# A change to a kernel

A Trainium2 kernel in Tile for eight cores. Each change is traced through the code before it is run; then its result is given, and at the end why.

## The inputs

From the reference program:

~~~python
D_MODEL = 2048
BATCH = 1
SEQ = 128
DEPTH = 2
DEC_BATCH = 1
DEC_SEQ = 512
PAST_LEN = 128
GRID_W = 64
N_HEADS = 16
N_KV_HEADS = 4
HEAD_DIM = 128
GROUP = N_HEADS // N_KV_HEADS
BRANCH = N_HEADS * HEAD_DIM
KV_W = N_KV_HEADS * HEAD_DIM
PROJ_W = 2 * BRANCH + 2 * KV_W
N_MIXERS = 2
N_WINDOW_LAYERS = (DEPTH + 1) // 2
WINDOW = 128
Q_BLOCK = 128
ROPE_THETA = 10000.0
EPS = 1e-6
NEG_INF = -1e30
kernel_name = "hybrid_dit_prefix_window_axial_gqa_step"
_drawn_inputs = setup_float32
def setup_float32(seed: int = 0) -> dict:
    key = jax.random.key(0)
    ks = jax.random.split(key, 14)
    f32 = jnp.float32
    cache_shape = (DEC_BATCH, DEPTH, PAST_LEN, N_KV_HEADS, HEAD_DIM)
    return {
        "x_prompt": jax.random.normal(ks[0], (BATCH, SEQ, D_MODEL), f32),
        "x_sample": jax.random.normal(ks[1], (DEC_BATCH, DEC_SEQ, D_MODEL), f32),
        "c": jax.random.normal(ks[2], (DEC_BATCH, D_MODEL), f32),
        "cache_k": jax.random.normal(ks[3], cache_shape, f32),
        "cache_v": jax.random.normal(ks[4], cache_shape, f32),
        "c_ctx": jax.random.normal(ks[5], (D_MODEL,), f32),
        "norm_g": 1.0 + 0.02 * jax.random.normal(ks[6], (DEPTH, D_MODEL), f32),
        "w_mod": 0.5 * D_MODEL ** -0.5 * jax.random.normal(ks[7], (DEPTH, D_MODEL, 3 * D_MODEL), f32),
        "b_mod": 0.02 * jax.random.normal(ks[8], (DEPTH, 3 * D_MODEL), f32),
        "w_in": D_MODEL ** -0.5 * jax.random.normal(ks[9], (DEPTH, D_MODEL, PROJ_W), f32),
        "q_norm_g": 1.0 + 0.02 * jax.random.normal(ks[10], (DEPTH, HEAD_DIM), f32),
        "k_norm_g": 1.0 + 0.02 * jax.random.normal(ks[11], (DEPTH, HEAD_DIM), f32),
        "sinks": jax.random.normal(ks[12], (N_WINDOW_LAYERS, N_HEADS), f32),
        "w_out": BRANCH ** -0.5 * jax.random.normal(ks[13], (DEPTH, BRANCH, D_MODEL), f32),
    }
def setup_float32(seed=0):
    import zlib
    import numpy as np
    out = dict(_drawn_inputs(seed))
    spreads = {}
    factors = {'cache_k': 5.351,
     'cache_v': 4.281,
     'norm_g': 2.9,
     'q_norm_g': 8.0,
     'k_norm_g': 2.82,
     'sinks': 8.0}
    for name, (base, spread) in spreads.items():
        noise = np.random.default_rng([zlib.crc32(name.encode()), seed]).standard_normal(out[name].shape)
        drawn = base * np.exp(spread * noise) if base else spread * noise
        out[name] = __import__('jax').numpy.asarray(drawn.astype(out[name].dtype))
    for name, factor in factors.items():
        out[name] = (out[name] * factor).astype(out[name].dtype)
    return out
def setup_inputs():
    return {k: jnp.asarray(v).astype(jnp.bfloat16) for k, v in setup_float32(0).items()}
~~~

## The kernel

This version passes the check below.

~~~python
import math
import numpy as np
import ml_dtypes
from concourse import mybir
import concourse.bass as bass
from concourse.libnrt import logical_to_physical_core_id
from concourse.replica_groups import get_dma_mask_from_physical
AF = mybir.ActivationFunctionType
ALU = mybir.AluOpType
AX = mybir.AxisListType
BF = mybir.dt.bfloat16
F32 = mybir.dt.float32
HF = mybir.dt.float16
P = 128
NC8 = 8
KT = 16
NCH = 5
EPS = 1e-6
NEG = -1e30
def input_shard_spec():
    r8 = ("core_a", "core_b", "hbm")
    r4 = ("core_a", "core_b")
    return {
        "x_prompt": (None, None, r8),
        "x_sample": (None, None, r8),
        "norm_g": (None, r8),
        "sinks": (None, r8),
        "cache_k": (None, None, None, r4, None),
        "cache_v": (None, None, None, r4, None),
        "w_out": (None, None, r8),
    }
def _consts():
    row = np.repeat(np.arange(8), 64).astype(np.float32)
    col = np.tile(np.arange(64), 8).astype(np.float32)
    inv = (np.float32(10000.0) ** (-np.arange(32, dtype=np.float32) / np.float32(32))).astype(np.float32)
    rang, cang = row[:, None] * inv, col[:, None] * inv
    t = np.zeros((P, 3, 5, 32), np.float32)
    for b in range(4):
        t[:, 0, b], t[:, 1, b] = np.cos(rang[b * P : (b + 1) * P]), np.sin(rang[b * P : (b + 1) * P])
    t[:, 0, 4], t[:, 1, 4] = np.cos(cang[:P]), np.sin(cang[:P])
    t[:, 2] = -t[:, 1]
    t = t.reshape(P, 480)
    i = np.arange(P)
    ident = np.eye(P, dtype=np.float32)
    prev = np.where(i[None, :] >= i[:, None], 0.0, NEG)
    nxt = np.where(i[None, :] <= i[:, None], 0.0, NEG)
    m = np.concatenate([ident, prev, nxt], axis=1)
    return np.ascontiguousarray(t.astype(np.float32)), np.ascontiguousarray(m.astype(ml_dtypes.bfloat16))
def kernel(tc, ins, outs):
    nc = tc.nc
    pid = nc.sync.partition_id()
    cs_np, m_np = _consts()
    cs_d = nc.inline_tensor(cs_np, name="rope_tab")
    m_d = nc.inline_tensor(m_np, name="mask_tab")
    sel_np = np.zeros((8, P, 4), np.float32)
    sel_np[0::2, :, 0], sel_np[1::2, :, 1], sel_np[0::2, :, 2] = 1.0, 1.0, -0.5
    sel_d = nc.inline_tensor(np.ascontiguousarray(sel_np.reshape(8 * P, 4)), name="sel_tab")
    pid_t = nc.tensor.partition_id()
    slot = (pid_t // 2) * 2
    def after(ins_, *deps):
        for d in deps:
            tc.add_manual_dep(
                ins_.ins, d.ins.name,
                mybir.DependencyInfo(mybir.DependencyClass.Sync, mybir.DependencyReason.DATA),
                reason="load pacing",
            )
    with (
        tc.sbuf_pool(name="const", bufs=1) as cp,
        tc.sbuf_pool(name="wt", bufs=1) as wp,
        tc.sbuf_pool(name="xch", bufs=1) as xp,
        tc.sbuf_pool(name="act", bufs=1) as ap_,
        tc.sbuf_pool(name="wk", bufs=2) as wk,
        tc.psum_pool(name="ps", bufs=1) as pp,
    ):
        h_all = [xp.tile([P, NC8, 2 * P], HF, name=f"hT_{c}") for c in range(NCH)]
        y_all = [xp.tile([P, NC8, 2 * P], HF, name=f"yT_{c}") for c in range(NCH)]
        hT = [h_all, h_all]
        yT = [y_all, y_all]
        ssq0_all = xp.tile([NC8, NCH * P], F32, name="ssq0_all")
        ssq1_all = [xp.tile([NC8, P], F32, name=f"ssq1_all{c}") for c in range(NCH)]
        kv_all = [xp.tile([P, NC8, P], HF, name=f"kv_all{c}") for c in range(NCH)]
        shared = [t[:] for t in h_all + y_all + ssq1_all + kv_all] + [ssq0_all[:]]
        nsem = 1 + 2 * NCH + 2 * NCH + NCH + 2 * NCH + NCH
        with (
            tc.collective(replica_groups=[list(range(8))], shared_outs=shared, sems=nsem) as cc,
            tc.manual_schedule(
                engines={
                    mybir.EngineType.PE, mybir.EngineType.DVE, mybir.EngineType.Activation,
                    mybir.EngineType.Pool, mybir.EngineType.SP,
                }
            ),
        ):
            sem_i = [0]
            def bcast(dst, src, pattern):
                s = cc.sems[sem_i[0]]
                sem_i[0] += 1
                inc = cc.remote_dma_broadcast_einops(dst, src, remote_sem=s, repeat=pattern)
                cc.wait_inc(s, inc, acquire=[dst])
            xtok = ap_.tile([P, NCH, 256], BF, name="xtok")
            nc.sync.dma_start(out=xtok[:, 0, :], in_=ins["x_prompt"][0])
            nc.sync.dma_start(out=xtok[:, 1:5, :], in_=ins["x_sample"][0].rearrange("(b p) c -> p b c", p=P))
            msk = cp.tile([P, 3 * P], BF, name="msk")
            ident, mprev, mnext = msk[:, 0:P], msk[:, P : 2 * P], msk[:, 2 * P : 3 * P]
            nc.scalar.dma_start(out=msk[:], in_=m_d[:, :])
            rows = cp.tile([36, P], BF, name="rows")
            rowsb = cp.tile([12, P], BF, name="rowsb")
            nc.scalar.dma_start(out=rows[0:16, :], in_=ins["c"][0].rearrange("(k p) -> k p", p=P))
            nc.scalar.dma_start(out=rows[16:32, :], in_=ins["c_ctx"].rearrange("(k p) -> k p", p=P))
            nc.scalar.dma_start(out=rows[32:36, :], in_=ins["norm_g"].rearrange("l (h p) -> (l h) p", p=P))
            wm = {}
            wq = [wp.tile([P, KT, 384], BF, name=f"wq{l}") for l in range(2)]
            wz, wo = {}, {}
            hist = []
            def paced(out, in_, depth=3):
                d = nc.sync.dma_start(out=out, in_=in_)
                if len(hist) >= depth:
                    after(d, hist[-depth])
                hist.append(d)
            def load_mod(l, whichs, depth=3):
                src = ins["w_mod"][l].rearrange("(k p) c -> p k c", p=P)
                if 2 in whichs:
                    wm[l, 2] = wp.tile([P, KT, 256], BF, name="wm_g")
                else:
                    wm[l, 0] = wp.tile([P, KT, 512], BF, name="wm_s")
                for w in whichs:
                    for k in range(0, KT, 4):
                        dst = wm[l, 2][:, k : k + 4, :] if w == 2 else wm[l, 0][:, k : k + 4, w * 256 : (w + 1) * 256]
                        paced(dst, src[:, k : k + 4, bass.ds(pid * 256 + w * 2048, 256)], depth)
            def load_wq(l, depths=(), half=None):
                depths = list(depths)
                src = ins["w_in"][l].rearrange("(k p) c -> p k c", p=P)
                for k in range(0, KT, 4):
                    if k == 8 and half is not None:
                        half()
                    r = slice(k, k + 4)
                    paced(wq[l][:, r, 0:256], src[:, r, bass.ds(pid * 256, 256)], depths.pop(0) if depths else 3)
                    paced(
                        wq[l][:, r, 256:384], src[:, r, bass.ds((pid // 2) * 128 + (pid % 2) * 512 + 4096, 128)],
                        depths.pop(0) if depths else 3,
                    )
            def load_wz(l, depth=3):
                src = ins["w_in"][l].rearrange("(k p) c -> p k c", p=P)
                wz[l] = wp.tile([P, KT, 256], BF, name="wz")
                for k in range(0, KT, 4):
                    paced(wz[l][:, k : k + 4, :], src[:, k : k + 4, bass.ds(pid * 256 + 2048, 256)], depth)
            def load_wo(l, depth=3):
                src = ins["w_out"][l].rearrange("(k p) c -> p k c", p=P)
                wo[l] = wp.tile([P, KT, 256], BF, name="wo")
                for k in range(0, KT, 4):
                    paced(wo[l][:, k : k + 4, :], src[:, k : k + 4, :], depth)
            load_mod(0, (0, 1), depth=5)
            for l in range(2):
                nc.sync.dma_start(
                    out=rowsb[6 * l : 6 * l + 6, :],
                    in_=ins["b_mod"][l].rearrange("(w r) -> w r", w=3)[:, bass.ds(pid * 256, 256)].rearrange(
                        "w (h p) -> w h p", p=P
                    ),
                )
            load_wz(0)
            cst = cp.tile([P, 3, 5, 32], F32, name="cst")
            gb = [cp.tile([P, 2, P], BF, name=f"gb{l}") for l in range(2)]
            snk = cp.tile([P, 2], BF, name="snk")
            sel = cp.tile([P, 4], F32, name="sel")
            nc.sync.dma_start(out=sel[:], in_=sel_d[bass.ds(pid * P, P), :])
            kctx = cp.tile([P, 2, P], BF, name="kctx")
            vctx = cp.tile([P, 2, P], BF, name="vctx")
            def load_gain(l):
                nc.sync.dma_start(out=gb[l][:, 0, :], in_=ins["q_norm_g"][l : l + 1, :].broadcast_to([P, P]))
                nc.sync.dma_start(out=gb[l][:, 1, :], in_=ins["k_norm_g"][l : l + 1, :].broadcast_to([P, P]))
            def load_ctx(l):
                nc.sync.dma_start(out=kctx[:, l, :], in_=ins["cache_k"][0, l, :, 0, :])
                nc.sync.dma_start(out=vctx[:, l, :], in_=ins["cache_v"][0, l, :, 0, :])
            load_gain(0)
            nc.sync.dma_start(out=snk[:], in_=ins["sinks"][0:1, :].broadcast_to([P, 2]))
            load_wq(0, (3, 3, 2, 2, 2, 2), half=lambda: nc.sync.dma_start(
                out=cst[:], in_=cs_d[:, :].rearrange("p (a b c) -> p a b c", a=3, b=5)))
            load_ctx(0)
            load_gain(1)
            load_ctx(1)
            nc.scalar.preload_act_table_set("natural_log_exp_and_others")
            eps2 = cp.tile([P, 3], F32, name="eps2")
            nc.vector.memset(eps2[:, 0:1], 2048.0 * EPS)
            nc.vector.memset(eps2[:, 1:2], 128.0 * EPS)
            nc.vector.memset(eps2[:, 2:3], 1.0)
            idh = cp.tile([P, P], HF, name="idh")
            nc.vector.tensor_copy(idh[:], ident)
            ones_b = cp.tile([P, P], BF, name="ones_b")
            nc.vector.memset(ones_b[:], 1.0)
            ones_f = cp.tile([NC8, P], F32, name="ones_f")
            nc.vector.memset(ones_f[:], 1.0)
            def ps(tag="pj", dt=HF):
                if tag == "pj":
                    return pp.tile([P, 512], F32, name="pj", bufs=2)
                if tag == "S":
                    return pp.tile([P, 1024], F32, name="S", bufs=2)
                if tag == "pt":
                    return pp.tile([P, 1024], dt, name="pt", bufs=2)
                if tag == "o":
                    return pp.tile([P, 512], F32, name="pt", bufs=2)
            x0T = ap_.tile([P, 2, NCH * P], BF, name="x0T")
            for g in range(0, 10, 5):
                pt = ps("pt", BF)
                for j in range(5):
                    nc.tensor.transpose(pt[:, j * P : (j + 1) * P], xtok[:, j, (g // 5) * P : (g // 5 + 1) * P], ident)
                nc.vector.tensor_copy(x0T[:, g // 5, :], pt[:, 0 : 5 * P])
            sq0 = ap_.tile([P, 2, NCH * P], BF, name="sq0")
            for h in range(2):
                nc.scalar.activation(sq0[:, h, :], x0T[:, h, :], AF.Square)
            row0 = cp.tile([1, NCH * P], F32, name="row0")
            for a, b in ((0, 512), (512, 640)):
                pr = ps()
                for h in range(2):
                    nc.tensor.matmul(pr[0:1, 0 : b - a], ones_b[:, 0:1], sq0[:, h, a:b], start=h == 0, stop=h == 1)
                nc.vector.tensor_copy(row0[:, a:b], pr[0:1, 0 : b - a])
            bcast(ssq0_all[:], row0[:], "R p f -> S (R p) f")
            pt = ps("pt", BF)
            nc.tensor.transpose(pt[:, 0:36], rows[:], ident[0:36, 0:36])
            vec = cp.tile([P, 48], F32, name="vec")
            nc.vector.tensor_copy(vec[:, 0:36], pt[:, 0:36])
            nc.vector.tensor_scalar(vec[:, 32:36], vec[:, 32:36], math.sqrt(2048.0), None, op0=ALU.mult)
            th_c = cp.tile([P, 32], F32, name="th_c")
            nc.vector.tensor_scalar(th_c[:], vec[:, 0:32], -80.0, None, op0=ALU.max)
            nc.scalar.activation(th_c[:], th_c[:], AF.Exp, scale=-1.0)
            nc.scalar.activation(th_c[:], th_c[:], AF.Ln, bias=eps2[:, 2:3])
            nc.scalar.activation(th_c[:], th_c[:], AF.Exp, scale=-1.0)
            sc = cp.tile([P, KT, 2], HF, name="sc")
            nc.vector.tensor_tensor(
                sc[:].rearrange("p k s -> p s k"), th_c[:].rearrange("p (s k) -> p s k", s=2),
                vec[:, 0:32].rearrange("p (s k) -> p s k", s=2), op=ALU.mult
            )
            def vecb():
                pt = ps("pt", BF)
                nc.tensor.transpose(pt[:, 0:12], rowsb[:], ident[0:12, 0:12])
                nc.vector.tensor_copy(vec[:, 36:48], pt[:, 0:12])
            modv = {}
            def mod_gemv(l, whichs, mid=None):
                pm = ps("o")
                for i, (w, h) in enumerate([(w, h) for w in whichs for h in range(2)]):
                    src = wm[l, 2] if w == 2 else wm[l, 0]
                    off = (0 if w == 2 else w * 256) + h * P
                    if i == 2 and mid is not None:
                        mid()
                    for k in range(KT):
                        nc.tensor.matmul(
                            pm[:, 2 * i : 2 * i + 2], src[:, k, off : off + P], sc[:, k, :], start=k == 0, stop=k == KT - 1
                        )
                n = 2 * len(whichs)
                m = cp.tile([P, n, 2], F32, name=f"mod{l}_{whichs[0]}")
                b0 = 36 + 6 * l + 2 * whichs[0]
                nc.vector.tensor_tensor(
                    m[:], pm[:, 0 : 2 * n].rearrange("p (i s) -> p i s", s=2),
                    vec[:, b0 : b0 + n].unsqueeze(2).broadcast_to([P, n, 2]), op=ALU.add,
                )
                return m
            def mod_ss(l, mid=None):
                m = mod_gemv(l, (0, 1), mid)
                a = cp.tile([P, 2, 2], F32, name=f"a{l}")
                for h in range(2):
                    gv = vec[:, 32 + 2 * l + h : 33 + 2 * l + h]
                    nc.vector.tensor_scalar(a[:, h, :], m[:, 2 + h, :], 1.0, gv, op0=ALU.add, op1=ALU.mult)
                modv[l] = (a, m)
            def mod_gate(l):
                m = mod_gemv(l, (2,))
                return m
            def rs_from(pss, n, name):
                rs = wk.tile([P, n], F32, name=name, bufs=2 if n == P else 1)
                nc.scalar.activation(rs[:], pss, AF.Ln, bias=eps2[:, 0:1])
                nc.scalar.activation(rs[:], rs[:], AF.Exp, scale=-0.5)
                return rs
            def h_own(l, c, xT, rs):
                a, m = modv[l]
                s = 1 if c == 0 else 0
                ho = wk.tile([P, 2, P], HF, name="ho", bufs=3)
                for h in range(2):
                    t = wk.tile([P, P], F32, name="ho_t", bufs=2)
                    nc.vector.scalar_tensor_tensor(t[:], xT[:, h, :], a[:, h, s : s + 1], rs, op0=ALU.mult, op1=ALU.mult)
                    nc.scalar.activation(ho[:, h, :], t[:], AF.Identity, bias=m[:, h, s : s + 1])
                bcast(hT[l][c][:], ho[:].rearrange("p a b -> p (a b)"), "R p f -> S p R f")
            rsb0 = []
            def rsb(a, b):
                pr = ps()
                nc.tensor.matmul(pr[:, 0 : b - a], ones_f[:], ssq0_all[:, a:b], start=True, stop=True)
                rsb0.append(rs_from(pr[:, 0 : b - a], b - a, "rs0" if a else "rs1"))
            def warm(n):
                w = ps("S")
                for i in range(n):
                    nc.tensor.matmul(w[:, 0:512], ident, wm[0, 0][:, i % 4, :], start=True, stop=True)
            warm(5)
            mod_ss(0, mid=lambda: (vecb(), rsb(0, 128)))
            h_own(0, 0, x0T[:, :, 0:P], rsb0[0][:])
            rsb(128, 640)
            warm(6)
            for c in range(1, NCH):
                rs = rsb0[1][:, (c - 1) * P : c * P] if c else rsb0[0][:]
                h_own(0, c, x0T[:, :, c * P : (c + 1) * P], rs)
            pend = [[], []]
            fill = []
            norms = {}
            def flush_norm():
                for key in list(norms):
                    norms.pop(key)()
            def defer(fn):
                pend[1].append(fn)
            def flush():
                pend[0], old = [], pend[0]
                for fn in old:
                    fn()
                pend[0], pend[1] = pend[1], []
            def tables(l):
                eng = nc.vector if l == 0 else nc.gpsimd
                g3 = cp.tile([P, 3, P], F32, name=f"g3_{l}")
                ta = cp.tile([P, 4, 3, P], F32, name="ta")
                tb = cp.tile([P, 4, 3, P], F32, name="tb")
                ops = []
                def gains():
                    eng.tensor_copy(g3[:, 0:2, :], gb[l][:, 0:1, :].broadcast_to([P, 2, P]))
                    eng.tensor_scalar(g3[:, 2, :], gb[l][:, 1, :], math.sqrt(128.0), sel[:, 0:1], op0=ALU.mult, op1=ALU.mult)
                ops.append(gains)
                gv = g3[:].rearrange("p h (a x f) -> p h a x f", a=2, x=2)
                def piece(dst, which, a, x, gx):
                    dv = dst[:].rearrange("p b h (a x f) -> p b h a x f", a=2, x=2)[:, :, :, a, x, :]
                    t = cst[:, which, 0:4, :] if a == 0 else cst[:, which, 4:5, :].broadcast_to([P, 4, 32])
                    t = t.unsqueeze(2).broadcast_to([P, 4, 3, 32])
                    g = gv[:, :, a, gx, :].unsqueeze(1).broadcast_to([P, 4, 3, 32])
                    eng.tensor_tensor(dv, t, g, op=ALU.mult)
                def ident_add(a, x):
                    dv = ta[:].rearrange("p b h (a x f) -> p b h a x f", a=2, x=2)[:, :, 2, a, x, :]
                    eng.tensor_scalar(dv, dv, sel[:, 1:2], None, op0=ALU.add)
                def gains1():
                    eng.tensor_scalar(g3[:, 2, :], g3[:, 2, :], sel[:, 1:2], None, op0=ALU.add)
                for a in range(2):
                    for x in range(2):
                        ops.append(lambda a=a, x=x: piece(ta, 0, a, x, x))
                        ops.append(lambda a=a, x=x: ident_add(a, x))
                        ops.append(lambda a=a, x=x: piece(tb, 2 if x == 0 else 1, a, x, 1 - x))
                ops.append(gains1)
                return g3, ta, tb, ops
            nsink = cp.tile([P, 2], F32, name="nsink")
            sinkf = cp.tile([P, 2], F32, name="sinkf")
            nc.vector.tensor_copy(sinkf[:], snk[:])
            nc.vector.tensor_scalar(nsink[:], snk[:], -1.0, None, op0=ALU.mult)
            def layer_attn_in(l):
                g3, ta, tb = tabs[l]
                st = {}
                st["kT"] = ap_.tile([P, 6, P], HF, name="kT")
                st["qT"] = [ap_.tile([P, 2, P], HF, name=f"qT{c}") for c in range(NCH)]
                st["sz"] = [ap_.tile([P, 2, P], BF, name=f"sz{c}") for c in range(NCH)]
                st["r3"] = [ap_.tile([P, 4], F32, name=f"r3_{c}") for c in range(NCH)]
                st["nr"] = [ap_.tile([P, 2], F32, name=f"nr_{c}") for c in range(NCH)]
                kT = st["kT"]
                last = {}
                def ctx():
                    pt = ps("pt", BF)
                    nc.tensor.transpose(pt[:, 0:P], kctx[:, l, :], ident)
                    nc.vector.tensor_copy(kT[:, 5, :], pt[:, 0:P])
                def pool_m2(c):
                    return l == 1 or c >= 3
                def swap_mult(eng, c):
                    qf = st["qf", c]
                    m2 = st["m2", c] = wk.tile([P, 3, P], F32, name="m2", bufs=2)
                    pv = qf[:].rearrange("p h (a x f) -> p (h a) x f", a=2, x=2)
                    tv = tb[:, c - 1].rearrange("p h (a x f) -> p (h a) x f", a=2, x=2)
                    mv = m2[:].rearrange("p h (a x f) -> p (h a) x f", a=2, x=2)
                    for x in range(2):
                        eng.tensor_tensor(mv[:, :, x, :], pv[:, :, 1 - x, :], tv[:, :, x, :], op=ALU.mult)
                def qkv(c):
                    if l == 1 and c:
                        while fill:
                            fill.pop(0)()
                    pj = ps()
                    st["pj", c] = pj
                    for k in range(KT):
                        last["qkv", c] = nc.tensor.matmul(
                            pj[:, 0:384], hT[l][c][:, k // 2, (k % 2) * P : (k % 2 + 1) * P], wq[l][:, k, :],
                            start=k == 0, stop=k == KT - 1,
                        )
                    qf = wk.tile([P, 3, P], F32, name="qf", bufs=2)
                    st["qf", c] = qf
                    nc.scalar.activation(qf[:].rearrange("p h d -> p (h d)"), pj[:, 0:384], AF.Copy)
                    r3 = st["r3"][c]
                    ss = wk.tile([P, 4], F32, name="ss", bufs=2)
                    junk = wk.tile([P, P], BF, name="junk", bufs=2)
                    for i in (2, 0, 1):
                        nc.scalar.activation(junk[:], qf[:, i, :], AF.Square, accum_out=ss[:, i : i + 1])
                    nc.scalar.activation(ss[:, 0:3], ss[:, 0:3], AF.Ln, bias=eps2[:, 1:2])
                    nc.scalar.activation(r3[:, 2:3], ss[:, 2:3], AF.Exp, scale=sel[:, 2:3])
                    nc.scalar.activation(r3[:, 0:2], ss[:, 0:2], AF.Exp, scale=-0.5)
                    if c and pool_m2(c):
                        swap_mult(nc.gpsimd, c)
                def post(c):
                    while fill:
                        fill.pop(0)()
                    qf = st["qf", c]
                    r3 = st["r3"][c]
                    qk = wk.tile([P, 3, P], HF, name="qk", bufs=3)
                    st["qk", c] = qk
                    if c == 0:
                        nc.vector.tensor_tensor(qk[:, 0:2, :], qf[:, 0:2, :], g3[:, 0:2, :], op=ALU.mult)
                        nc.vector.scalar_tensor_tensor(
                            qk[:, 2, :], qf[:, 2, :], r3[:, 2:3], g3[:, 2, :], op0=ALU.mult, op1=ALU.mult
                        )
                    else:
                        b = c - 1
                        if not pool_m2(c):
                            swap_mult(nc.vector, c)
                        m2 = st["m2", c]
                        m1 = wk.tile([P, 3, P], F32, name="m1", bufs=1)
                        nc.vector.tensor_tensor(m1[:], qf[:], ta[:, b], op=ALU.mult)
                        nc.vector.tensor_tensor(m1[:, 2, :], m1[:, 2, :], m2[:, 2, :], op=ALU.add)
                        nc.vector.tensor_scalar(qk[:, 2, :], m1[:, 2, :], r3[:, 2:3], None, op0=ALU.mult)
                        nc.vector.tensor_tensor(qk[:, 0:2, :], m1[:, 0:2, :], m2[:, 0:2, :], op=ALU.add)
                    bcast(kv_all[c][:], qk[:, 2, :], "R p f -> S p R f")
                    nc.vector.tensor_scalar(st["nr"][c][:], r3[:, 0:2], -1.0, None, op0=ALU.mult)
                def kvout():
                    kvb = wk.tile([P, NC8, P], BF, name="kvb", bufs=1)
                    nc.vector.tensor_copy(kvb[:], kv_all[0][:])
                    for i in range(2):
                        nc.sync.dma_start(
                            out=outs[2 + i][0, l],
                            in_=kvb[:].rearrange("p (j two) f -> p j two f", two=2)[:, :, i, :],
                        )
                def tr(c):
                    qk = st["qk", c]
                    pt = ps("pt")
                    for i in range(2):
                        nc.tensor.transpose(pt[:, i * P : (i + 1) * P], qk[:, i, :], idh[:])
                    nc.vector.tensor_copy(st["qT"][c][:].rearrange("p h t -> p (h t)"), pt[:, 0:256])
                def trk(c):
                    pt = ps("pt")
                    nc.tensor.transpose(pt[:, 0:P], kv_all[c][:, bass.ds(slot, 1), :].rearrange("p a b -> p (a b)"), idh[:])
                    nc.vector.tensor_copy(kT[:, c, :], pt[:, 0:P])
                def zproj(c):
                    pj = ps()
                    for h in range(2):
                        for k in range(KT):
                            last["z", c] = nc.tensor.matmul(
                                pj[:, h * P : (h + 1) * P], wz[l][:, k, h * P : (h + 1) * P],
                                hT[l][c][:, k // 2, (k % 2) * P : (k % 2 + 1) * P],
                                start=k == 0, stop=k == KT - 1,
                            )
                    th = wk.tile([P, 2, 256], F32, name="th", bufs=2)
                    nc.vector.tensor_scalar(th[:, 0, :], pj[:, 0:256], -80.0, None, op0=ALU.max)
                    nc.scalar.activation(th[:, 1, :], th[:, 0, :], AF.Exp, scale=-1.0)
                    nc.scalar.activation(th[:, 1, :], th[:, 1, :], AF.Ln, bias=eps2[:, 2:3])
                    nc.scalar.activation(th[:, 1, :], th[:, 1, :], AF.Exp, scale=-1.0)
                    defer(lambda: nc.gpsimd.tensor_tensor(
                        st["sz"][c][:].rearrange("p h t -> p (h t)"), th[:, 1, :], th[:, 0, :], op=ALU.mult
                    ))
                def keys(c):
                    if c == 0:
                        return [0], {}
                    if l == 0:
                        lo, hi = max(1, c - 1), min(4, c + 1)
                        masks = {}
                        if c - 1 >= 1:
                            masks[c - 1] = mprev
                        if c + 1 <= 4:
                            masks[c + 1] = mnext
                        return list(range(lo, hi + 1)) + [5], masks
                    return [1, 2, 3, 4, 5], {}
                def smax2(c):
                    slots, masks = keys(c)
                    n = len(slots) * P
                    S = ps("S")[:].rearrange("p (h k) -> p h k", h=2)
                    for h in range(2):
                        q = st["qT"][c][:, h, :]
                        j = 0
                        while j < len(slots):
                            s0 = slots[j]
                            if s0 in masks:
                                nc.tensor.matmul(S[:, h, j * P : (j + 1) * P], q, kT[:, s0, :], start=True, stop=False)
                                nc.tensor.matmul(S[:, h, j * P : (j + 1) * P], ident, masks[s0], start=False, stop=True)
                                j += 1
                                continue
                            e = j
                            while e < len(slots) and slots[e] == s0 + (e - j) and slots[e] not in masks:
                                e += 1
                            nc.tensor.matmul(
                                S[:, h, j * P : e * P], q, kT[:, s0 : s0 + e - j, :].rearrange("p a b -> p (a b)"),
                                start=True, stop=True,
                            )
                            j = e
                    rm = wk.tile([P, 10], F32, name="rm", bufs=6)
                    nc.vector.reduce_max(rm[:, 0:2], S[:, :, 0:n], axis=AX.X)
                    nc.vector.tensor_tensor(rm[:, 2:4], rm[:, 0:2], st["nr"][c][:], op=ALU.mult)
                    nc.vector.tensor_tensor(rm[:, 2:4], rm[:, 2:4], nsink[:], op=ALU.min)
                    nc.vector.tensor_tensor(rm[:, 6:8], rm[:, 2:4], sinkf[:], op=ALU.add)
                    st["S", c] = S, rm
                    flush_norm()
                def exps(c):
                    n = len(keys(c)[0]) * P
                    S, rm = st["S", c]
                    Pm = wk.tile([P, 2, 4 * P], HF, name="Pm", bufs=4)
                    for h in range(2):
                        nc.scalar.activation(
                            Pm[:, h, 0:n], S[:, h, 0:n], AF.Exp, bias=rm[:, 2 + h : 3 + h],
                            scale=st["r3"][c][:, h : h + 1], accum_out=rm[:, 4 + h : 5 + h],
                        )
                    nc.scalar.activation(rm[:, 8:10], rm[:, 6:8], AF.Exp)
                    st["Pm", c] = Pm
                    def norm():
                        nc.vector.tensor_tensor(rm[:, 4:6], rm[:, 4:6], rm[:, 8:10], op=ALU.add)
                        nc.vector.reciprocal(rm[:, 8:10], rm[:, 4:6])
                        for h in range(2):
                            nc.vector.tensor_scalar(Pm[:, h, 0:n], Pm[:, h, 0:n], rm[:, 8 + h : 9 + h], None, op0=ALU.mult)
                    norms[l, c] = norm
                def ptr2(c):
                    slots, _ = keys(c)
                    n = len(slots)
                    PT = st["PT", c] = wk.tile([P, 5, 2, P], HF, name="PT", bufs=2)
                    Pm = st["Pm", c]
                    if (l, c) in norms:
                        flush_norm()
                    pt = ps("pt")
                    for h in range(2):
                        for j in range(n):
                            nc.tensor.transpose(pt[:, (2 * j + h) * P : (2 * j + h + 1) * P], Pm[:, h, j * P : (j + 1) * P], idh[:])
                    nc.scalar.activation(
                        PT[:, 0:n].rearrange("p j h q -> p (j h q)"), pt[:, 0 : 2 * n * P], AF.Copy
                    )
                def smax(c, h):
                    slots, masks = keys(c)
                    n = len(slots) * P
                    S = ps("S")
                    S = S[:, 0:n]
                    q = st["qT"][c][:, h, :]
                    j = 0
                    while j < len(slots):
                        s0 = slots[j]
                        if s0 in masks:
                            nc.tensor.matmul(S[:, j * P : (j + 1) * P], q, kT[:, s0, :], start=True, stop=False)
                            nc.tensor.matmul(S[:, j * P : (j + 1) * P], ident, masks[s0], start=False, stop=True)
                            j += 1
                            continue
                        e = j
                        while e < len(slots) and slots[e] == s0 + (e - j) and slots[e] not in masks and (e // 4) == (j // 4):
                            e += 1
                        nc.tensor.matmul(
                            S[:, j * P : e * P], q, kT[:, s0 : s0 + e - j, :].rearrange("p a b -> p (a b)"),
                            start=True, stop=True,
                        )
                        j = e
                    rm = wk.tile([P, 4], F32, name="rm", bufs=6)
                    nc.vector.reduce_max(rm[:, 0:1], S, axis=AX.X)
                    if l == 0:
                        nc.vector.tensor_scalar(
                            rm[:, 1:2], rm[:, 0:1], st["nr"][c][:, h : h + 1], nsink[:, h : h + 1], op0=ALU.mult, op1=ALU.min
                        )
                    else:
                        nc.vector.tensor_scalar(rm[:, 1:2], rm[:, 0:1], st["nr"][c][:, h : h + 1], None, op0=ALU.mult)
                    Pm = wk.tile([P, 2, 4 * P], HF, name="Pm", bufs=4)[:].rearrange("p a b -> p (a b)")
                    nc.scalar.activation(
                        Pm[:, 0:n], S, AF.Exp, bias=rm[:, 1:2], scale=st["r3"][c][:, h : h + 1], accum_out=rm[:, 2:3]
                    )
                    if l == 0:
                        nc.scalar.activation(rm[:, 3:4], sinkf[:, h : h + 1], AF.Exp, bias=rm[:, 1:2])
                    st["Pm", c, h] = Pm
                    def norm():
                        if l == 0:
                            nc.vector.tensor_tensor(rm[:, 2:3], rm[:, 2:3], rm[:, 3:4], op=ALU.add)
                        nc.vector.reciprocal(rm[:, 3:4], rm[:, 2:3])
                        nc.vector.tensor_scalar(Pm[:, 0:n], Pm[:, 0:n], rm[:, 3:4], None, op0=ALU.mult)
                    flush_norm()
                    norms[l, c, h] = norm
                def ptr(c, h):
                    slots, _ = keys(c)
                    n = len(slots) * P
                    if h == 0:
                        st["PT", c] = wk.tile([P, 5, 2, P], HF, name="PT", bufs=2)
                    PT, Pm = st["PT", c], st["Pm", c, h]
                    if (l, c, h) in norms:
                        flush_norm()
                    pt = ps("pt")
                    for j in range(len(slots)):
                        nc.tensor.transpose(pt[:, j * P : (j + 1) * P], Pm[:, j * P : (j + 1) * P], idh[:])
                    src = pt[:, 0:n].rearrange("p (j q) -> p j q", q=P)
                    if h == 0 and l == 0 and c > 0:
                        nc.vector.tensor_copy(PT[:, 0 : len(slots), h, :], src)
                    else:
                        nc.scalar.activation(PT[:, 0 : len(slots), h, :], src, AF.Copy)
                def pv(c):
                    slots, _ = keys(c)
                    PT = st["PT", c]
                    o = ps("o")
                    for j, s0 in enumerate(slots):
                        vv = vctx[:, l, :] if s0 == 5 else kv_all[s0][:, bass.ds(slot + 1, 1), :].rearrange("p a b -> p (a b)")
                        nc.tensor.matmul(
                            o[:, 0:256], vv, PT[:, j].rearrange("p h q -> p (h q)"), start=j == 0, stop=j == len(slots) - 1
                        )
                    yo = wk.tile([P, 256], HF, name="yo", bufs=3)
                    nc.vector.tensor_tensor(yo[:], o[:, 0:256], st["sz"][c][:].rearrange("p h t -> p (h t)"), op=ALU.mult)
                    bcast(yT[l][c][:], yo[:], "R p f -> S p R f")
                return {"q": qkv, "t": tr, "z": zproj, "e": None if l else exps, "s": smax if l else smax2, "x": ptr if l else ptr2, "v": pv, "k": kvout, "p": post, "u": trk, "h": ctx}
            tabs = {}
            def mk_tables(l):
                g3, ta, tb, tops = tables(l)
                tabs[l] = (g3, ta, tb)
                fill.extend(tops)
            mk_tables(0)
            lay = {0: layer_attn_in(0)}
            gates = {}
            gateb = []
            x1T = ap_.tile([P, 2, NCH * P], F32, name="x1T")
            x1b = ap_.tile([P, 2, NCH * P], HF, name="sq0")
            o0 = {}
            def O0(c):
                s = 1 if c == 0 else 0
                pj = ps()
                for o in range(2):
                    for k in range(KT):
                        o0["last", c] = nc.tensor.matmul(
                            pj[:, o * P : (o + 1) * P], wo[0][:, k, o * P : (o + 1) * P],
                            yT[0][c][:, k // 2, (k % 2) * P : (k % 2 + 1) * P], start=k == 0, stop=k == KT - 1,
                        )
                cs = slice(c * P, (c + 1) * P)
                for o in range(2):
                    nc.vector.scalar_tensor_tensor(
                        x1T[:, o, cs], pj[:, o * P : (o + 1) * P], gates[0][:, o, s : s + 1], x0T[:, o, cs], op0=ALU.mult, op1=ALU.add
                    )
                sq = wk.tile([P, 2, P], BF, name="sq1", bufs=2)
                nc.scalar.activation(sq[:], x1T[:, :, cs], AF.Square)
                defer(lambda: nc.scalar.activation(x1b[:, :, cs], x1T[:, :, cs], AF.Copy))
                o0["sq", c] = sq
            def R0(c):
                pr = ps("o")
                sq = o0["sq", c]
                for o in range(2):
                    nc.tensor.matmul(pr[0:1, 0:P], ones_b[:, 0:1], sq[:, o, :], start=o == 0, stop=o == 1)
                row = wk.tile([1, P], F32, name="row1", bufs=2)
                nc.vector.tensor_copy(row[:], pr[0:1, 0:P])
                bcast(ssq1_all[c][:], row[:], "R p f -> S (R p) f")
            def B0(c):
                pr2 = ps("o")
                nc.tensor.matmul(pr2[:, 0:P], ones_f[:], ssq1_all[c][:], start=True, stop=True)
                rs = rs_from(pr2[:, 0:P], P, "rs1")
                h_own(1, c, x1T[:, :, c * P : (c + 1) * P], rs[:])
            dgs = []
            def gateD():
                for s in range(2):
                    for h in range(2):
                        dg = wk.tile([P, P], HF, name="dg", bufs=4)
                        nc.vector.tensor_scalar(dg[:], ident, gates[1][:, h, s : s + 1], None, op0=ALU.mult)
                        dgs.append(dg)
            def gateB():
                for s in range(2):
                    pg = ps("o")
                    for h in range(2):
                        nc.tensor.matmul(pg[:, h * P : (h + 1) * P], ones_b[:], dgs[2 * s + h][:], start=True, stop=True)
                    gt = cp.tile([P, 256], F32, name=f"gateb{s}")
                    nc.vector.tensor_copy(gt[:], pg[:, 0:256])
                    gateb.append(gt)
            x1tok = {}
            def X1(c):
                if not x1tok:
                    x1tok[0] = ap_.tile([P, NCH, 256], HF, name="xtok")
                pt = ps("pt")
                for h in range(2):
                    nc.tensor.transpose(pt[:, h * P : (h + 1) * P], x1b[:, h, c * P : (c + 1) * P], idh[:])
                nc.vector.tensor_copy(x1tok[0][:, c, :], pt[:, 0:256])
            oos = {}
            def O1(c):
                s = 1 if c == 0 else 0
                pj = ps()
                for k in range(KT):
                    nc.tensor.matmul(
                        pj[:, 0:256], yT[1][c][:, k // 2, (k % 2) * P : (k % 2 + 1) * P], wo[1][:, k, :],
                        start=k == 0, stop=k == KT - 1,
                    )
                t = wk.tile([P, 256], F32, name="ot", bufs=1)
                nc.vector.tensor_tensor(t[:], pj[:, 0:256], gateb[s][:], op=ALU.mult)
                oo = wk.tile([P, 256], BF, name="oo", bufs=5)
                nc.vector.tensor_tensor(oo[:], t[:], x1tok[0][:, c, :], op=ALU.add)
                oos[c] = oo
            def J1(*chunks):
                sm = {}
                for c in chunks:
                    sm[c] = cc.sems[sem_i[0]]
                    sem_i[0] += 1
                for arm in tc.SwitchCoreId([mybir.EngineType.Pool, mybir.EngineType.SP]):
                    rank = arm.logical % 8
                    base = arm.logical - rank
                    node = arm.node_id_4
                    phys = [logical_to_physical_core_id(base + r, node) for r in range(8)]
                    masks = [get_dma_mask_from_physical(p, phys[0]) for p in phys]
                    for c in chunks:
                        cc.remote_dma(
                            h_all[c][:, rank, :].bitcast(BF), oos[c][:], remote_sem=sm[c],
                            pid=phys[0] % 8, routing_id=arm.pa.rid, dma_engine_mask=masks[rank],
                        )
                    if rank == 0:
                        for c in chunks:
                            cc.wait_inc(sm[c], sum(bin(m).count("1") for m in masks), acquire=[h_all[c][:]])
                            dst = outs[0][0] if c == 0 else outs[1][0, (c - 1) * P : c * P, :]
                            nc.sync.dma_start(out=dst, in_=h_all[c][:].bitcast(BF).rearrange("p r f -> p (r f)"))
            def gate(l):
                gates[l] = mod_gate(l)
            glob = {
                "o": O0, "r": R0, "b": B0, "O": O1, "J": J1, "f": flush_norm, "m": lambda: mod_ss(1), "g": gate, "j": lambda: mk_tables(1), "Y": gateD, "W": gateB, "I": X1,
                "A": lambda: load_mod(0, (2,)), "B": lambda: load_wo(0), "C": lambda: load_mod(1, (0, 1), 2),
                "D": lambda: load_wq(1, (2,) * 8), "E": lambda: load_wz(1, 2), "F": lambda: load_mod(1, (2,), 2), "G": lambda: load_wo(1, 2),
            }
            def run(text):
                for tok in text.split():
                    f, a = tok[0], [int(x) for x in tok[1:]]
                    first = f in "qQzZoOpP"
                    if first:
                        flush()
                        if f not in "oOpz":
                            flush_norm()
                    if f in glob:
                        glob[f](*a)
                    elif f == "N":
                        lay[1] = layer_attn_in(1)
                    elif f.islower():
                        lay[0][f](*a)
                    else:
                        lay[1][f.lower()](*a)
                    if f in "ABCDEFG":
                        continue
                    if not first:
                        flush()
                    if f in "zogm" or 1 in tabs:
                        for _ in range(1 if 1 in tabs else 0):
                            if fill:
                                fill.pop(0)()
            run("z0 z1 z2 q0 p0 q1 p1 A B C t0 q2 h p2 D q3 u0 t1 s0 e0 p3 q4 z3 u1 u2 t2 s1 e1 t3 u3 x0 z4 f p4 v0 s2 x1 e2 g0 E F u4 t4 s3 e3 v1 j x2 m")
            run("s4 e4 v2 f o0 x3 x4 r0 v3 o1 v4 b0 o2 r1 k o3 r2 b1 N Q0 r3 b2 o4 P0 G Q1 H r4 b3 P1 T0 Z0 b4")
            run("Q2 U0 P2 T1 Q3 U1 S00 S01 P3 T2 Q4 U2 X00 g1 P4 Z1 X01 T3 Y Z2 I0 V0 U3 W T4 K I1 Z3 I2 U4 S10 I3 S11 I4 Z4 S20 X10 S21 X11 O0 J0")
            run("S30 X20 V1 S31 X21 S40 X30 V2 S41 X31 f O1 X40 V3 J1 X41 O2 V4 J2 O3 J3 O4 J4")
~~~

## The check

Each version is built for the chip and then run in the instruction-level simulator with its race detector on. The run must end, and the outputs must be finite and agree with the reference within bounds. A version can fail by a data race, a semaphore race, a deadlock, NaN or inf, wrong values, a read of memory that it has not written, or a refusal by the build. The simulator fills memory that was never written with NaN and refuses most reads of bytes that still belong to an earlier tile. Tile gives a tile its slot at its first write; tiles of one tag take their slots in the order in which the code first writes them, while other ready work may be reordered; a deadlock over slots is found when the kernel is built.

## Change 1, to the kernel above

~~~diff
--- before.py
+++ after.py
@@ -705,7 +705,7 @@
                     first = f in "qQzZoOpP"
                     if first:
                         flush()
-                        if f not in "oOpz":
+                        if f not in "oOpzPZ":
                             flush_norm()
                     if f in glob:
                         glob[f](*a)
@@ -723,7 +723,7 @@
                         for _ in range(1 if 1 in tabs else 0):
                             if fill:
                                 fill.pop(0)()
-            run("z0 z1 z2 q0 p0 q1 p1 A B C t0 q2 h p2 D q3 u0 t1 s0 e0 p3 q4 z3 u1 u2 t2 s1 e1 t3 u3 x0 z4 f p4 v0 s2 x1 e2 g0 E F u4 t4 s3 e3 v1 j x2 m")
-            run("s4 e4 v2 f o0 x3 x4 r0 v3 o1 v4 b0 o2 r1 k o3 r2 b1 N Q0 r3 b2 o4 P0 G Q1 H r4 b3 P1 T0 Z0 b4")
-            run("Q2 U0 P2 T1 Q3 U1 S00 S01 P3 T2 Q4 U2 X00 g1 P4 Z1 X01 T3 Y Z2 I0 V0 U3 W T4 K I1 Z3 I2 U4 S10 I3 S11 I4 Z4 S20 X10 S21 X11 O0 J0")
-            run("S30 X20 V1 S31 X21 S40 X30 V2 S41 X31 f O1 X40 V3 J1 X41 O2 V4 J2 O3 J3 O4 J4")
+            run("z0 z1 z2 z3 z4 q0 p0 q1 p1 A B C t0 q2 h p2 D q3 u0 t1 s0 e0 p3 q4 u1 u2 t2 s1 e1 t3 u3 x0 p4 f v0 j s2 x1 e2 g0 E F u4 t4 s3 e3 v1 m")
+            run("s4 x2 e4 v2 f x3 o0 x4 v3 r0 v4 o1 b0 o2 r1 o3 r2 b1 N o4 r3 b2 Q0 k r4 P0 b3 Q1 H G P1 T0 b4 Z0")
+            run("Q2 U0 P2 T1 Q3 U1 S00 S01 P3 T2 Q4 U2 X00 P4 X01 T3 V0 U3 Z1 g1 T4 U4")
+            run("S10 Y S11 Z2 S20 X10 I0 S21 X11 W V1 Z3 S30 X20 I1 S31 X21 V2 Z4 K S40 X30 O0 I2 S41 X31 V3 f X40 J0 I3 X41 O1 V4 I4 J1 O2 J2 O3 J3 O4 J4")
~~~

### Trace

1. Hunks.
- `if f not in "oOpzPZ":` drops the `flush_norm()` before layer 1's `P` and `Z`; it touches `norms`, `rm` and `Pm`.
- The first `run` moves z3 and z4 to the front and `j` to after v0; tags pj, th, ta, tb.
- The second moves x2 and x3, puts v3 and v4 before o1, and moves o4, Q0, `k`, b3 and b4; tags PT, Pm, sq1, qf; buffers `kv_all`, `h_all`.
- The third and fourth move Z1-Z4, g1, Y, W, I, K and J0; `sz`, `xtok`, `h_all`.

2. Are norms still emitted before their Pm is transposed? `ptr` has `if (l, c, h) in norms: flush_norm()` and `smax` flushes before it registers. S01's norm waits through P3 and is emitted at Q4, before X01. S11's passes Z2 and is emitted in S20. Closed by the guard in `ptr`.

3. th has two slots, and its reader is deferred. z0 defers f0; z1's flush moves it to pend[0]; z2's flush emits f0 before the third th is written. z3 emits f1, z4 f2, q0 f3. Each slot's reader precedes its rewrite.

4. PT has two slots. Order: x0, v0, x1, v1, x2, v2, x3, x4, v3, v4. x3 takes x1's slot after v1; x4 takes x2's after v2. Pm has four: e4 takes e0's slot after x0. sq1: o2 follows r0, o3 follows r1, o4 follows r2. qk: p3 follows t0, p4 follows t1. No slot cycle.

5. ta and tb have one slot each. `j` now follows v0, and p4, the last layer 0 reader, precedes it. Fourteen ops, one popped per token, are done well before P1. Closed.

6. Does each new order have its inputs? g1 precedes Y, Y precedes W, W precedes O0. I0 precedes O0, I1 precedes O1, I4 precedes O2. Z1's deferred `sz` write is emitted well before V1; likewise Z2/V2, Z3/V3, Z4/V4. Semaphores: 1+10+10+5+10+5 = 41, still `nsem`.

7. `h_all[c]` is rewritten remotely twice. b_c needs every core's ssq1[c], sent after o_c, and z_c and q_c precede that on PE. J_c needs every core's V_c: Z0 precedes V0, Z1 V1, Z2 V2, Z3 V3, Z4 V4. `y_all[c]` is rewritten by V_c, after b_c, which needs every core's ssq1[c], sent after o_c. Closed.

8. `kv_all[0]` is rewritten by every core's layer 1 P0: `bcast(kv_all[c][:], qk[:, 2, :], "R p f -> S p R f")`. Layer 0 readers on the receiving core are u0, v0 and `k`: `nc.vector.tensor_copy(kvb[:], kv_all[0][:])`. What puts core A's `k` before core B's P0?
Before the change: `r1 k o3 r2 b1 N Q0 r3 b2 o4 P0`. A's `k` precedes A's r2 row copy on VectorE. B's b2 consumes `ssq1_all[2]` from all cores, and B's P0 VectorE work follows b2's. The chain k, r2, b2, P0 holds.

9. After: `o3 r2 b1 N o4 r3 b2 Q0 k r4 P0 b3`. B's P0 now depends on Q0 (`h_all[0]`, A's b0), b2 (A's r2), o4 (A's v4) and B's own r4. On A all of b0, r2 and v4 are issued before `k`. The first exchanges that A sends after `k` are r4 and P0 itself. `ssq1_all[4]` is read only in b4, after P1, and b3 consumes r3, which is also before `k`. So no consumed data carries A's `k` to B's P0.

10. Could r4's own wait order it? `cc.wait_inc(s, inc, acquire=[dst])` follows r4's broadcast. If that wait blocks the queue that issues P0's broadcast, B's P0 would follow A's r4, hence A's `k`. The lines that choose the engine of the wait and of the broadcast are not printed. `acquire=[dst]` names the buffer whose readers must wait, and P0's send reads `qk`, not `ssq1_all[4]`. A's dependency tracking orders A's own accesses; it cannot hold B's write. The Trainium skill's overview says that engines are independent and unsynchronised access to the same memory is a real hazard.

11. Other kv chunks: P1 rewrites `kv_all[1]`, last read in v2, which precedes all of b0; closed. K reads the layer 1 data, which nothing rewrites.

12. The slots, norms, `h_all` and `y_all` hold up. The one lost order is `k`'s read of `kv_all[0]` against a peer's layer 1 P0 write. The forecast is a data race on `kv_all[0]`, unless r4's wait stands on the sending queue.

Verdict before the run: it fails with a data race (chance of passing: 36 in 100).

### Result

The version failed with a data race.

~~~text
concourse.bass_interp.WorkerRaceCondition: Worker process crashed during simulation: 1 (exit code 1), 2 (exit code 1), 3 (exit code 1), 4 (exit code 1), 5 (exit code 1), 6 (exit code 1), 7 (exit code 1), 8 (exit code 1)
Worker 1 raised bass_rust.RaceCondition: Multi-core race on kv_all0_132: prior op issued by core 0, current op issued by core 4 (detected on core 0)
WRITE(kv_all0_132) without proper synchronization with prior op READ(kv_all0_132) which is core 0 DVE instruction #158, but this WRITE is only synchronized with core 0 DVE instructions through #150.
Prior Instruction I-1520 : DVE TensorCopy wait:S[collective_6_88]>=16 out=[dt.bfloat16@kvb_1519_set:[[1024, 128], [1, 1024]]] in=[dt.float16@kv_all0_132_set:[[1024, 128], [1, 1024]]]  update:S[DVE_88]++1 layer=timed_kernel
Current Instruction I-1533 :  PL RemoteDMABroadcastHostgenTriggerAnt wait:S[DVE_88]>=161 out=[dt.float16@kv_all0_132_set:[[1024, 128], [1, 1024]]] in=[dt.float16@qk_1530_set+256:[[384, 128], [1, 128]]] contiguous_bytes=256 remote_sem=125 remote_sem_name=collective_24_88 local_sem_update=SyncUpdate(sync_type='semaphore', id=154, ant_name='DMAHOSTGEN1_88', update_mode='sem-add-imm', update_value=16, update_reg=None) src_stride_d=0 src_stride_i=262144 src_stride_j=0 dst_stride_s=256 dst_stride_i=262144 dst_stride_j=0 dim_i=128 dim_j=1 dst_shared=False cce=0 cce_dtype=0 replica_group_size=8 port_p [cut]
Prior Instruction Traceback:
File "kernel.py", line 727, in kernel
run("s4 x2 e4 v2 f x3 o0 x4 v3 r0 v4 o1 b0 o2 r1 o3 r2 b1 N o4 r3 b2 Q0 k r4 P0 b3 Q1 H G P1 T0 b4 Z0")
File "kernel.py", line 715, in run
lay[0][f](*a)
File "kernel.py", line 416, in kvout
nc.vector.tensor_copy(kvb[:], kv_all[0][:])
~~~

## Trying a fix

Step 9 found this. Core 0's `k` copy is DVE #158; core 4's P0 broadcast is ordered only behind core 0's DVE #150, which by count is r2's row copy. A repair must put `k` ahead of r2, whose row b2 consumes before P0; the old place does.

~~~diff
--- before.py
+++ after.py
@@ -725,5 +725,5 @@
                                 fill.pop(0)()
             run("z0 z1 z2 z3 z4 q0 p0 q1 p1 A B C t0 q2 h p2 D q3 u0 t1 s0 e0 p3 q4 u1 u2 t2 s1 e1 t3 u3 x0 p4 f v0 j s2 x1 e2 g0 E F u4 t4 s3 e3 v1 m")
-            run("s4 x2 e4 v2 f x3 o0 x4 v3 r0 v4 o1 b0 o2 r1 o3 r2 b1 N o4 r3 b2 Q0 k r4 P0 b3 Q1 H G P1 T0 b4 Z0")
+            run("s4 x2 e4 v2 f x3 o0 x4 v3 r0 v4 o1 b0 o2 r1 k o3 r2 b1 N o4 r3 b2 Q0 r4 P0 b3 Q1 H G P1 T0 b4 Z0")
             run("Q2 U0 P2 T1 Q3 U1 S00 S01 P3 T2 Q4 U2 X00 P4 X01 T3 V0 U3 Z1 g1 T4 U4")
             run("S10 Y S11 Z2 S20 X10 I0 S21 X11 W V1 Z3 S30 X20 I1 S31 X21 V2 Z4 K S40 X30 O0 I2 S41 X31 V3 f X40 J0 I3 X41 O1 V4 I4 J1 O2 J2 O3 J3 O4 J4")
~~~

Each core now issues `kvb`'s copy before r2's row copy on VectorE. A peer's b2 needs that row, and its P0 multiplies follow b2's on VectorE, so the write comes after the read. `k` uses no PSUM tile and no semaphore slot; its single `kvb` slot is next used in K. A second fault could hide in the reordered layer 1, but its exchanges recount as ordered. Chance of passing: 90 in 100.

The patched version passed the check.

The run confirms that `k` ahead of r2 cures the race; the patched version was not run on a chip. It restores a data chain rather than quieting the check, and gives up only the change's later place for `k`. Between o3 and r2 would also do. The try's "A repair must put `k` ahead of r2" is too strong: `k` before r3, with b3 moved before P0, would order the write too (not run).

## Why change 1 failed

A `repeat=` broadcast is a push, and `cc.wait_inc` by default makes this core's later accesses of the `acquire=` buffers wait. So a remote write follows a peer's read only if something ordered after that read has reached the writing core, directly or through other cores, and the write is ordered behind it. Before the change, b2's use of r2's row protected `kv_all[0]`. r4's row is first consumed in b4, too late for P0.

A chip could be harmed, likely seldom (not run): if core 0 lags, layer 1 K/V replaces the layer 0 data bound for `outs[2 + i][0, l]`.

The trace in hindsight. The forecast was right, and by the real cause. Steps 8 and 9 decided it, and they hold: the chain "k, r2, b2, P0" was cut, and A's first exchanges after `k` "are r4 and P0 itself". Step 10 rested on a doubt about r4's wait; by default `cc.wait_inc` only declares the count, executes nothing and holds no engine, so the doubt falls away. The trace named no second fault, and the patched version, which keeps every other move of the change, passed.

To carry over. When a token reorder moves a read of a buffer that peers rewrite by broadcast, find an exchange, or a chain of them through other cores, that is ordered after that read, and check that each peer's rewrite is ordered behind its use of that exchange.
